# A change to a kernel

A Trainium2 kernel in raw Bass. Each change is traced through the code before it is run; then its result is given, and at the end why.

## The inputs

From the reference program:

~~~python
D_MODEL = 1024
BATCH = 1
SEQ = 128
DEPTH = 2
DEC_BATCH = 1
DEC_SEQ = 256
PAST_LEN = 128
GRID_W = 64
CHUNK = 128
EPS = 1e-6
A_GROUPS = 8
A_GROUP_DIM = 64
A_WIDTH = A_GROUPS * A_GROUP_DIM
B_HEADS = 8
B_QK_DIM = 64
B_V_DIM = 2 * B_QK_DIM
B_QK_WIDTH = B_HEADS * 2 * B_QK_DIM
B_WIDTH = B_HEADS * B_V_DIM
ROPE_THETA = 10000.0
ROPE_AXIS_DIM = B_QK_DIM // 2
ROPE_FREQS = ROPE_AXIS_DIM // 2
C_GROUPS = 4
C_GROUP_DIM = 128
C_WIDTH = C_GROUPS * C_GROUP_DIM
N_BRANCHES = 3
SPLIT_SIZES = (A_WIDTH, A_WIDTH, B_QK_WIDTH, B_QK_WIDTH, B_WIDTH, C_WIDTH, N_BRANCHES * D_MODEL)
IN_COLS = A_WIDTH * 2 + B_QK_WIDTH * 2 + B_WIDTH + C_WIDTH + N_BRANCHES * D_MODEL
N_EXPERTS = 16
N_EXPERT_GROUPS = 4
EXPERTS_PER_GROUP = N_EXPERTS // N_EXPERT_GROUPS
TOP_K = 2
D_EXPERT = 512
kernel_name = "hybrid_flow_prefix_diffattn_gmlp_fnet_moe"
_drawn_inputs = setup_inputs
def setup_inputs(seed: int = 0) -> dict:
    key = jax.random.key(seed)
    ks = iter(jax.random.split(key, 40))
    f32 = jnp.float32
    def nrm(shape, scale=1.0):
        return jax.random.normal(next(ks), shape, f32) * scale
    D = D_MODEL
    return {
        'x_prompt': nrm((BATCH, SEQ, D)),
        'x_sample': nrm((DEC_BATCH, DEC_SEQ, D)),
        'cache_k': nrm((DEC_BATCH, DEPTH, PAST_LEN, B_HEADS, 2 * B_QK_DIM)),
        'cache_v': nrm((DEC_BATCH, DEPTH, PAST_LEN, B_HEADS, B_V_DIM)),
        'c': nrm((DEC_BATCH, D)),
        'c_ctx': nrm((D,)),
        'w_mod': nrm((DEPTH, D, 6 * D), 0.1 * D ** -0.5),
        'b_mod': nrm((DEPTH, 6 * D), 0.02),
        'norm1_w': 1.0 + nrm((DEPTH, D), 0.02),
        'norm2_w': 1.0 + nrm((DEPTH, D), 0.02),
        'w_in': nrm((DEPTH, D, IN_COLS), D ** -0.5),
        'a_norm_w': 1.0 + nrm((DEPTH, A_WIDTH), 0.02),
        'a_w_s': nrm((DEPTH, A_GROUPS, CHUNK, CHUNK), CHUNK ** -0.5),
        'a_b_s': 1.0 + nrm((DEPTH, A_GROUPS, CHUNK), 0.1),
        'q_norm_w': 1.0 + nrm((DEPTH, B_QK_DIM), 0.02),
        'k_norm_w': 1.0 + nrm((DEPTH, B_QK_DIM), 0.02),
        'lambda_qk': nrm((DEPTH, 4, B_QK_DIM), 0.1),
        'subln_w': 1.0 + nrm((DEPTH, B_V_DIM), 0.02),
        'w_br_a': nrm((DEPTH, A_WIDTH, D), A_WIDTH ** -0.5),
        'w_br_b': nrm((DEPTH, B_WIDTH, D), B_WIDTH ** -0.5),
        'w_br_c': nrm((DEPTH, C_WIDTH, D), C_WIDTH ** -0.5),
        'w_out': nrm((DEPTH, D, D), D ** -0.5),
        'router_w': nrm((D, N_EXPERTS), D ** -0.5),
        'router_b': nrm((N_EXPERTS,), 0.01),
        'w_e_gate': nrm((DEPTH, N_EXPERTS, D, D_EXPERT), D ** -0.5),
        'w_e_up': nrm((DEPTH, N_EXPERTS, D, D_EXPERT), D ** -0.5),
        'w_e_down': nrm((DEPTH, N_EXPERTS, D_EXPERT, D), D_EXPERT ** -0.5),
    }
def setup_inputs(seed=0):
    import zlib
    import numpy as np
    out = dict(_drawn_inputs(seed))
    spreads = {}
    factors = {'cache_k': 3.346,
     'cache_v': 2.938,
     'norm1_w': 2.834,
     'norm2_w': 8.0,
     'a_norm_w': 8.0,
     'a_b_s': 8.0,
     'q_norm_w': 8.0,
     'k_norm_w': 2.8,
     'lambda_qk': 8.0,
     'subln_w': 8.0,
     'router_b': 6.254}
    for name, (base, spread) in spreads.items():
        noise = np.random.default_rng([zlib.crc32(name.encode()), seed]).standard_normal(out[name].shape)
        drawn = base * np.exp(spread * noise) if base else spread * noise
        out[name] = __import__('jax').numpy.asarray(drawn.astype(out[name].dtype))
    for name, factor in factors.items():
        out[name] = (out[name] * factor).astype(out[name].dtype)
    return out
~~~

## The kernel

This version passes the check below. Parts that the changes do not touch are left out, as marked.

~~~python
import math
import concourse.bass as bass
from concourse import mybir
F32 = mybir.dt.float32
F32R = mybir.dt.float32r
I32 = mybir.dt.int32
ACT = mybir.ActivationFunctionType
ALU = mybir.AluOpType
AX = mybir.AxisListType
P = 128
DEPTH = 2
D = 1024
NT = 3
T = NT * P
KD = D // P
# ... lines 16 to 21 left out
NE = 16
# ... lines 23 to 48 left out
for _name, _g, _s in BRANCHES[:2]:
    for _h in range(2):
        USES.append(("gate", _g, _h, 4))
        USES.append(("br", _name, _h, _s // 2))
USES += [("gate", BRANCHES[2][1], h, 4) for h in range(2)]
# ... lines 54 to 59 left out
def lay_stream():
# ... lines 61 to 68 left out
    for l in range(DEPTH):
        for i, n in enumerate(FIRST_ORDER if l == 0 else ()):
# ... lines 71 to 89 left out
PAIR_CHUNK = [c for c, (kind, _) in enumerate(CHUNKS) if kind == "pair"]
MOD_CHUNK = {which: c - 1 for c, (kind, which) in enumerate(CHUNKS) if kind == "mod"}
# ... lines 92 to 94 left out
MOD_COUNT = {(l, n, half): 2 * i + half + 1 for i, (l, n) in enumerate(BLOCKS) for half in range(2)}
def own_slot(l, n, half):
    if n in MOD_FRONT:
        return 4 + (MOD_AHEAD if l else FIRST_OWN).index((n, half)), l + 1
    if n in MOD_DENSE:
        return half, 5 * l + MOD_DENSE.index(n) + 1
# ... lines 101 to 108 left out
GATE_USES = [u for u, use in enumerate(USES) if use[0] == "gate"]
BR_USES = [u for u, use in enumerate(USES) if use[0] == "br"]
# ... lines 111 to 120 left out
AUX = R_YA + 4
R_YB = AUX
# ... lines 123 to 129 stand in the diff
PARTS_IN = ('gathered0', 'gathered1', 'parts_in2')
NO_TOKEN = 2 * T
COMBINED = 6
PER = dict(
# ... lines 134 to 143 left out
    qkT_acc=HEADS, qT_done=HEADS, kT_done=HEADS, score_acc=2 * HEADS, score_max=3 * HEADS,
    exp_done=3 * HEADS, diff_done=3 * HEADS, aT_acc=2 * HEADS, aT_copied=2 * HEADS,
# ... lines 146 to 152 stand in the diff
    comb_acc=COMBINED, comb_done=COMBINED, x_ready=NT,
    small_in=16 * 4, cache_in=16 * 2, kv_out=16 * 2, dft_in=16 * 3,
# ... lines 155 to 164 left out
def build(nc, io):
    sems = {}
    def sem(name):
        if name not in sems:
            sems[name] = nc.alloc_semaphore(name)
        return sems[name]
    def at(name, l, k):
        return l * PER[name] + CREDIT.get(name, 0) + k
    top = [(nc.sbuf_base + 63) // 64 * 64]
    def place(name, shape, dt, offset=None):
        size = 4 * math.prod(shape[1:])
        if offset is None:
            offset = top[0]
            top[0] += (size + 31) // 32 * 32
        return nc.alloc_sbuf_tensor_at(name, shape, dt, offset=offset)
# ... lines 180 to 183 left out
    x = place("x", [P, NT, D], F32)
# ... lines 185 to 197 left out
    gbc = place("gbc", [P, 2, 2, D], F32)
    side = gbc_at + 8 * D
# ... lines 200 to 202 left out
    merged = place("merged", [P, NT, D], F32, r_uv)
    xn = place("xn", [P, NT, D], F32, r_uv)
# ... lines 205 to 213 left out
    vv = place("vv", [P, NT, D], F32, r_vv)
# ... lines 215 to 220 left out
    junk = place("junk", [P, D], F32, r_yc)
    full = place("full", [P, 2, T], F32, r_yc + 4096)
    qsq = place("qsq", [P, D], F32, side + 4096)
# ... lines 224 to 242 left out
    h2 = place("h2", [P, NT, D], F32, r_qk)
    xg = place("xg", [P, 2, ROW], F32, r_qk + 12288)
    y = place("y", [P, NT, D], F32, r_vv)
# ... lines 246 to 248 left out
    oe_rows = [place("oe_row_even", [P, D], F32, r_ya), place("oe_row_odd", [P, D], F32, r_z)]
    y_second = [place("y_second0", [P, D], F32, gbc_at), place("y_second1", [P, D], F32, gbc_at + 4096),
                place("y_second2", [P, D], F32, r_z + 8192)]
    oes = [place("oe_even", [P, 2, D], F32R, r_ya), place("oe_odd", [P, 2, D], F32R, r_z)]
    oe = place("oe_over", [P, 2, D], F32R, r_ya + 8192)
    pickT1 = place("pickT_over", [P, NT, P], F32R, r_ya + 16384)
    eaT_last = place("eaT_last", [P, 2, 4, P], F32R, r_uv)
    sg = place("sg", [P, W], F32, r_kc)
    ae = place("ae", [P, W], F32, r_kc + 2048)
    rt = place("rt", [P, 8, 192], F32, r_z)
    ident = place("ident", [P, P], F32)
    tri = place("tri", [P, 2, P], F32, r_kc + 7168)
    iota = place("iota", [P, T], F32, r_f + 4096)
# ... lines 262 to 272 stand in the diff
    sel2 = place("sel2", [P, 2], F32)
    selb = place("selb", [P, 2, P], F32)
    rope0 = place("rope0", [P, 2, 2, P], F32, r_yc + 9216)
# ... lines 276 to 300 left out
    gate = place("gate", [P, NT, 2 * NE], F32)
    cnt = place("cnt", [P, 8], F32)
    flag = place("flag", [P, 2], I32)
    assert top[0] <= nc.sbuf_usable_end, (top[0], nc.sbuf_usable_end)
# ... lines 305 to 311 stand in the diff
    w_out = io["w_out"].rearrange("l k n -> (l k) n")
    w_br = {b: io["w_br_" + b].rearrange("l k n -> (l k) n") for b in "abc"}
    w_eg = io["w_e_gate"].rearrange("l e k n -> (l e k) n")
# ... lines 315 to 319 left out
        def link(self, ins):
            self.n += 1
            ins.then_inc(self.sem, 1)
            self.eng.wait_ge(self.sem, self.n)
# ... lines 324 to 342 left out
    def is_expert(e, n):
        return isinstance(e, int) and e == n
# ... lines 345 to 364 left out
    def sync_program(sp):
# ... lines 366 to 368 left out
        def load(c, src, row, col):
# ... lines 370 to 372 left out
            sp.dma_start(raw[:, c % RAW, :, :],
                         src[bass.ds(row, 2 * P), col:col + W].rearrange("(k p) n -> p k n", p=P)
                         ).then_inc(landed[c % RAW], 16)
        def load_mod(l, n, half):
            for i in range(2):
                load(MOD_CHUNK[l, n, half] + i, w_mod, l * D + half * W + 2 * P * i, n * W)
        def small_loads(l):
            rows = [(lamv[:, :, :], io["lambda_qk"][bass.ds(l, 1), :, :].broadcast_to([P, 4, DQ])),
                    (rope0[:, :, :, :], io["t_rope"]),
                    (anorm[:, :], io["a_norm_w"][bass.ds(l, 1), :].broadcast_to([P, W])),
                    (ws[:, :, :], io["a_w_s"][bass.ds(l, 1), :, :, :].rearrange("a g p q -> p (a g) q"))]
            for i, name in enumerate(("q_norm_w", "k_norm_w")):
                for m in range(MAPS):
                    sp.dma_start(qkn[:, i, m, :], io[name][bass.ds(l, 1), :].broadcast_to([P, DQ])
# ... lines 387 to 391 left out
        for i, n in enumerate(FIRST_ORDER):
# ... lines 393 to 399 left out
            for half in range(2):
                if in_own_buffer(0, n, half):
                    slot, _ = own_slot(0, n, half)
                    sp.dma_start(own[slot][:, :, :],
                                 w_mod[bass.ds(half * W, 4 * P), n * W:(n + 1) * W].rearrange("(k p) n -> p k n", p=P)
# ... lines 405 to 407 left out
        for l in range(DEPTH):
            p = DENSE0[l]
            for kind, which, half, pairs in USES:
                for k in range(pairs):
# ... lines 412 to 415 left out
                    if kind == "in":
                        load(c, w_in, l * D + 2 * P * k, which * W)
                    elif kind == "gate":
                        load(c, w_in, l * D + 2 * P * k, IN_COLS - 3 * D + which * D + half * W)
                    elif kind == "br":
                        load(c, w_br[which], l * pairs * 2 * P + 2 * P * k, half * W)
                    else:
                        load(c, w_out, l * D + 2 * P * k, half * W)
                    p += 1
                    i, odd = divmod(p - DENSE0[l] - CLEAR_AT, 2)
                    if 0 <= i < 6 and odd == 0:
                        sp.dma_start(part_rows[i * P:(i + 1) * P, :], io["t_zeros"].broadcast_to([P, D])).then_inc(sem("zeroed"), 16)
# ... lines 428 to 438 left out
            def load_up(e, i, q):
                place = expert_chunk(l, 0, q)[0]
                src = (w_eg, w_eu)[i // 4]
                sp.dma_start(raw[:, place, :, :],
                             src[bass.ds((l * NE + e) * D + i % 4 * 2 * P, 2 * P), :].rearrange("(p k) n -> p k n", k=2)
                             ).then_inc(landed[place], 16)
            def load_down(e, i, q):
                place = expert_chunk(l, 0, q)[0]
                if is_expert(e, NE - 1):
                    src = w_ed[bass.ds((l * NE + e) * W + i % 2 * 2 * P, 2 * P), i // 2 * W:(i // 2 + 1) * W].rearrange("(k p) n -> p k n", p=P)
                else:
                    src = w_ed[bass.ds((l * NE + e) * W + i * P, P), :].rearrange("p (k n) -> p k n", k=2)
# ... lines 451 to 458 left out
            def expert(e, k):
                last = is_expert(e, NE - 1)
# ... lines 461 to 467 left out
            def turn(e, b):
                for i in range(6):
                    sp.wait_ge(sem(f"over_dve{l}"), over_at("dve", e, b, OVER_DVE["pick"] if i == 0 else OVER_DVE[f"c{i - 1}"]))
                    src = (w_eg, w_eg, w_eu, w_eu, w_ed, w_ed)[i]
                    row = (l * NE + e) * (D if i < 4 else W) + (i % 2 * W if i < 4 else 0)
                    col = 0 if i < 4 else (i % 2) * W
                    sp.dma_start(raw[:, 0:2, :, :].rearrange("p c k n -> p (c k) n"), src[bass.ds(row, 4 * P), col:col + W].rearrange("(k p) n -> p k n", p=P)
# ... lines 475 to 481 left out
    def tensor_program(pe):
        T3 = ((0, 0), (0, 1), (1, 0))
        def mm3(out, act_hl, w_hl, start, stop):
            for n, (i, j) in enumerate(T3):
# ... lines 486 to 498 left out
        def mod_part(l, n, half, bank):
# ... lines 500 to 511 left out
            if n in GATES and half:
                pe.wait_ge(sem("brow_in"), 32 * (l + 1))
                last = pe.matmul(ps[0:32, bank, :], selb[0:1, 0, 0:32], brow[0:1, GATES.index(n), :], start=False, stop=True)
            last.then_inc(sem("mod_used"), 1)
        def turn_columns(l, n, slot, bank, at0):
            pe.wait_ge(sem("modrow_done"), BLOCKS.index((l, n)) + 1)
# ... lines 518 to 521 left out
        def spread_gate(l, n, slot, bank, g):
            if g == 0:
                pe.wait_ge(sem("modrow_done"), BLOCKS.index((l, n)) + 1)
            pe.matmul(ps[:, bank, :], selb[:, g, :], modrow[:, slot, :], start=True, stop=True
                      ).then_inc(sem("gate_acc"), 1)
        def gates_before(l, n, g):
            return 2 * GATE_BLOCKS.index((l, n)) + g
# ... lines 529 to 531 left out
        def block_part(blocks, n, half):
            i = [m for _, m in blocks].index(n)
            l = blocks[i][0]
            if i >= 2 and half == 0:
                pe.wait_ge(sem("modrow_done"), BLOCKS.index((l, n)) - 1)
            mod_part(l, n, half, i % 2)
        def block_columns(blocks, n):
            i = [m for _, m in blocks].index(n)
            turn_columns(blocks[i][0], n, i % 2, 5, 8 * n)
        def block_gate(blocks, n, g, bank=2):
            i = [m for _, m in blocks].index(n)
# ... lines 543 to 545 left out
        def front_columns(n):
            turn_columns(0, n, FIRST_ORDER.index(n) % 2, 5, 8 * n)
        for half in range(2):
# ... lines 549 to 558 left out
        for l in range(DEPTH):
# ... lines 560 to 587 left out
            def bank_free(prev, t):
                if prev < FIRST_BR:
                    pe.wait_ge(sem("in_evac"), at("in_evac", l, prev + 1))
                elif prev in GATE_USES:
                    pe.wait_ge(sem("gate_evac"), at("gate_evac", l, 3 * GATE_USES.index(prev) + t + 1))
                else:
                    pe.wait_ge(sem("br_evac"), at("br_evac", l, 3 * BR_USES.index(prev) + t + 1))
            def dense():
                p = DENSE0[l]
                for u, (kind, which, half, pairs) in enumerate(USES[:-1]):
# ... lines 598 to 671 left out
            def beside_dense(p):
# ... lines 673 to 698 left out
                elif p == 64:
                    mod_part(l, 5, 0, 7)
                    mod_part(l, 5, 1, 7)
                    pe.wait_ge(sem("gate_evac"), at("gate_evac", l, 3 * GATE_USES.index(AFTER) + 3))
# ... lines 703 to 829 left out
            for h in range(HEADS):
                if h and h % 2 == 0:
                    pump(2 if h == 4 else 1)
                if h < 2:
                    if h == 0:
                        pe.wait_ge(sem("modrow_done"), BLOCKS.index((l, 5)) + 1)
# ... lines 836 to 1090 left out
            for u, (t, half) in enumerate(LAST_UNITS):
                if t == 0:
                    pe.wait_ge(sem("out_ready"), at("out_ready", l, 2 + half))
                if LAST_BANKS[u] in LAST_BANKS[:u]:
                    pe.wait_ge(sem("comb_done"), at("comb_done", l, LAST_BANKS.index(LAST_BANKS[u]) + 1))
# ... lines 1096 to 1100 left out
    def scalar_program(act):
        chain = Chain(act, "act_chain")
        link = chain.link
# ... lines 1104 to 1128 left out
        def gate_row(l, n, bank, g):
            act.wait_ge(sem("gate_acc"), 2 * GATE_BLOCKS.index((l, n)) + g + 1)
            act.activation(gbc[:, n // 10, g, (n % 2) * W:(n % 2 + 1) * W], ps[:, bank, :], ACT.Copy
                           ).then_inc(sem("gate_done"), 1)
        def mod_columns(l, n, bank):
            act.wait_ge(sem("col_acc"), COL_BLOCKS.index((l, n)) + 1)
            o = 8 * (n - MOD_DENSE[0])
            act.activation(mcol[:, o:o + 8], ps[:, bank, 0:8], ACT.Copy).then_inc(sem("mcol_done"), 1)
        def block_row(blocks, n):
            i = [m for _, m in blocks].index(n)
            if i >= 2 and blocks[i - 2][1] not in GATES:
                act.wait_ge(sem("col_acc"), COL_BLOCKS.index(blocks[i - 2]) + 1)
# ... lines 1141 to 1159 left out
        for l in range(DEPTH):
# ... lines 1161 to 1236 left out
            def evac(u):
# ... lines 1238 to 1241 left out
                if kind == "gate":
                    n = GATE_USES.index(u)
# ... lines 1244 to 1283 left out
            if l == 0:
                act.wait_ge(sem("const_in"), 16 * N_CONST)
                act.wait_ge(sem("rw_zero"), 4)
                act.activation(tokens_r[:, :, :], tokens[:, :, :], ACT.Copy)
# ... lines 1288 to 1327 left out
            for dst, name in ((kc, "cache_k"), (vc, "cache_v")):
                act.dma_start(dst[:, :, :], io[name][0, bass.ds(l, 1), :, :, :].rearrange("a s h d -> s (a h) d")
# ... lines 1330 to 1360 left out
            act.dma_start(io["new_v"][0, bass.ds(l, 1), :, :, :].rearrange("a s h d -> s (a h) d"),
                          vv[:, 0, :].rearrange("p (h d) -> p h d", h=HEADS)).then_inc(sem("kv_out"), 16)
            act.wait_ge(sem("qk_normed"), at("qk_normed", l, 1))
            act.dma_start(io["new_k"][0, bass.ds(l, 1), :, :, :].rearrange("a s h d -> s (a h) d"),
# ... lines 1365 to 1420 left out
            for i in range(2):
                n = GATES[2 * i]
                act.dma_start(brow[0:1, 2 * i:2 * i + 2, :],
                              io["b_mod"][bass.ds(l, 1), n * W:(n + 2) * W].rearrange("a (n w) -> a n w", w=W)
# ... lines 1425 to 1482 left out
            def row_copy(i):
                t, half = i // 2, i % 2
                base = 6 if t == 1 else 2
                act.wait_ge(sem("back_acc"), at("back_acc", l, i + 1))
# ... lines 1487 to 1493 stand in the diff
            if more:
                block_row(blocks, 1)
# ... lines 1496 to 1511 left out
                block_row(blocks, 3)
            else:
# ... lines 1514 to 1521 stand in the diff
            else:
                gate_row(l, 11, 1, 1)
            def expert_hi(e, q):
                place, value = expert_chunk(l, e, q)
                act.wait_ge(landed[place], value)
                if isinstance(e, int) and e == 0 and q < RING:
                    act.wait_ge(sem("pair_used"), MOE0[l] - (MOE0[l] - 1 - q) % RING)
                elif not (isinstance(e, int) and e == 0 and q < RING_MOE):
# ... lines 1530 to 1539 left out
            def act_hi(count, dst=eaT):
                act.wait_ge(sem("eT_acc"), at("eT_acc", l, 1) + count)
                act.activation(dst[:, 0, :, :], ps[:, 0, :].rearrange("p (k n) -> p k n", k=4), ACT.Copy
                               ).then_inc(sem("eT_hi"), 1)
            def out_row(e, k):
                act.wait_ge(sem("pair_used"), used_at(l, e, HEAD + 11))
                if not (isinstance(e, int) and e < 2):
                    name = f"scattered{k % 2}"
                    act.wait_ge(sem(name), (e - k % 2) * 8 + at(name, l, 0))
                act.activation(oe_rows[k % 2][:, :].rearrange("p (b n) -> p b n", b=2), ps[:, 4:6, :], ACT.Identity,
                               scale=slot_gate[:, k % 4:k % 4 + 1]).then_inc(sem("out_hi"), 1)
            def out_hi(k, pair):
                act.wait_ge(sem("pair_used"), pair)
                act.wait_ge(sem("scattered0"), at("scattered0", l, 16 * LOOSE // 2))
                act.activation(oes[k % 2][:, 0, :].rearrange("p (b n) -> p b n", b=2), ps[:, 4:6, :], ACT.Identity,
                               scale=slot_gate[:, k % 4:k % 4 + 1]).then_inc(sem("out_hi"), 1)
            def expert(e, k):
                late = isinstance(e, int)
                if is_expert(e, NE - 1):
                    out_hi(k + 3, used_at(l, e, HEAD - 1))
                    return
                if not is_expert(e, 0):
                    out_row(e - 1, k + 3)
                expert_hi(e, 14)
                act_hi(e)
                for q in (15, 16, 17):
                    expert_hi(e, q)
                gate_part(e, used_at(l, e, HEAD + 3))
                expert_hi(e, 18)
                expert_hi(e, 19)
                if not (late and e + 2 >= NE):
                    rows_hi(at("X_acc", l, 4) + e, k + 2)
                for q in range(20, 24 if is_expert(e, NE - 2) else 26):
                    expert_hi(e, q)
                if is_expert(e, NE - 2):
                    act_hi(NE - 1, eaT_last)
            expert_hi(0, 0)
            if more:
                gate_row(l, 10, 2, 1)
            for half in range(2):
                act.wait_ge(sem("X_acc"), at("X_acc", l, 1 + half))
                act.activation(xeT[:, 0, 0, 4 * half:4 * half + 4, :], ps[:, 3 + half, :].rearrange("p (k n) -> p k n", k=4), ACT.Copy
# ... lines 1582 to 1597 left out
            for half in range(2):
                act.wait_ge(sem("pair_used"), used_at(l, NE - 1, HEAD + 1 + 2 * half))
                act.activation(oes[1][:, 0, half * W:(half + 1) * W], ps[:, 6 + half, :], ACT.Identity,
                               scale=slot_gate[:, k:k + 1]).then_inc(sem("out_hi"), 1)
# ... lines 1602 to 1627 left out
    def gpsimd_program(pool):
        def low_parts(first, end):
            for p in range(first, end):
                if LOW[p][0] == "lo_pool":
# ... lines 1632 to 1640 stand in the diff
        pool.memset(mask[:, NT, :], 0.0).then_inc(sem("rw_zero"), 1)
        for l in range(DEPTH):
            low_parts(DENSE0[l], MOE0[l])
            pool.dma_start(table_slots, no_token[:, :]).then_inc(sem("table"), 16)
            last_row = pool.to_reg(T - 1)
            last_slot = pool.to_reg(P * NE - 1)
            def fetch_rows(e, k):
                if e < PICKED:
                    pool.wait_ge(sem("idx_ready"), at("idx_ready", l, 1) + e)
                    index = slot_index[:, e:e + 1]
                else:
                    pool.wait_ge(sem("xe_ready"), at("xe_ready", l, e))
                    index = slot_table[:, e, 0:1]
# ... lines 1654 to 1663 stand in the diff
                                        oe_rows[k % 2][:, :], None,
                                        bounds_check=last_part, oob_is_err=False).then_inc(sem(name), 16)
            last_part = pool.to_reg(2 * T - 1)
# ... lines 1667 to 1669 left out
            pool.wait_ge(sem("table"), at("table", l, 16))
            pool.wait_ge(sem("slot_done"), at("slot_done", l, 2))
            for t in range(NT):
                for s in range(2):
                    pool.indirect_dma_start(table_rows[:, :],
                                            bass.IndirectOffsetOnAxis(ap=table_row[:, t, s:s + 1], axis=0),
                                            table_data[:, t, s, :], None,
                                            bounds_check=last_slot, oob_is_err=False).then_inc(sem("table"), 16)
            fetch_rows(2, 2)
            pool.wait_ge(sem("table"), at("table", l, 16 * (2 * NT + 1)))
            pool.dma_start(slot_table[:, :, :].rearrange("p e c -> p (e c)"), table_slots).then_inc(sem("table"), 16)
            pool.wait_ge(sem("table"), at("table", l, 16 * (2 * NT + 2)))
# ... lines 1682 to 1687 left out
            for t in range(NT):
                both = part_rows[2 * P * t:2 * P * (t + 1), :].rearrange("(p s) n -> p s n", s=2)
                for s, dst in enumerate((y[:, t, :], y_second[t][:, :])):
# ... lines 1691 to 1694 left out
    def vector_program(dve):
        chain = Chain(dve, "dve_chain")
        link = chain.link
# ... lines 1698 to 1712 left out
        def columns(l, i):
            if i == 0:
                dve.wait_ge(sem("col_acc"), COL_BLOCKS.index((l, 3)) + 1)
# ... lines 1716 to 1726 left out
        for l in range(DEPTH):
            def aux(r):
                return ps[:, 6 + r % 2, :]
            def tile_mean(n):
                t = n % NT
                dve.wait_ge(sem("sumsq"), at("sumsq", l, n + 1))
                if n < NT:
                    dve.tensor_scalar(st[:, 3 + t:4 + t], st[:, t:t + 1], 1.0 / D, EPS, ALU.mult, ALU.add
                                      ).then_inc(sem("meansq"), 1)
                else:
                    dve.tensor_scalar(st[:, 3 + t:4 + t], st[:, t:t + 1], st[:, 12 + t:13 + t], 1.0 / D, ALU.add, ALU.mult
# ... lines 1738 to 1743 left out
            def norm_cols(which, r0):
                def low(j):
                    dve.wait_ge(sem("hT_hi"), at("hT_hi", l, which * KD + j + 1))
                    dve.sem_inc(sem("aux_free"), 1)
                    dve.tensor_tensor(hTl[:, j, :], full[:, j % 2, :], hTh[:, j, :].bitcast(F32), ALU.subtract
# ... lines 1749 to 1766 left out
            def split_lo(out, hi_part, r, name, n, ready):
                dve.wait_ge(sem(name), at(name, l, n + 1))
                dve.tensor_tensor(out, aux(r)[:, 0:T], hi_part.bitcast(F32), ALU.subtract
# ... lines 1770 to 1789 left out
            dve.tensor_reduce(lam[:, 0:2], lamv[:, 0:4:2, :], AX.X, ALU.add).then_inc(sem("lam_dot"), 1)
# ... lines 1791 to 1801 left out
            def sums(s):
                three = slice(s * NT, (s + 1) * NT)
                for t in range(NT):
                    i = s * NT + t
                    dve.wait_ge(sem("qk_sumsq"), at("qk_sumsq", l, i + 1))
                    dve.tensor_reduce(qst[:, i, :], qsq[:, :].rearrange("p (n d) -> p n d", d=DQ), AX.X, ALU.add
# ... lines 1808 to 1866 left out
            link(dve.tensor_tensor(lam[:, 4:5], lam[:, 3:4], lam[:, 2:3], ALU.subtract))
            dve.tensor_tensor(lam[:, 5:6], lam[:, 4:5], laminit[:, l, 0:1], ALU.subtract
# ... lines 1869 to 1920 left out
            def maxima(h):
                for t in (1, 0, 2):
# ... lines 1923 to 1929 left out
                    link(dve.tensor_reduce(mx[:, t, :], src, AX.X, ALU.max))
# ... lines 1931 to 1957 left out
            for t in range(NT):
                dve.wait_ge(sem("o_sq"), at("o_sq", l, t + 1))
                dve.tensor_reduce(qst[:, t, 0:8], o_sq[:, t, :].rearrange("p (h d) -> p h d", h=HEADS), AX.X, ALU.add
# ... lines 1961 to 1971 left out
            for h in range(HEADS):
                r = R_YB + h
                dve.wait_ge(sem("yb_hi"), at("yb_hi", l, h + 1))
                dve.scalar_tensor_tensor(ybT[:, h, 1, :], aux(r)[:, 0:T], subc[:, 0:1], ybT[:, h, 0, :].bitcast(F32),
                                         ALU.mult, ALU.subtract).then_inc(sem("aux_free"), 1)
                dve.wait_ge(sem("aux_free"), at("aux_free", l, r + 1))
                dve.sem_inc(sem("yb_ready"), 1)
            def merged_lo(k):
                r = R_MERGED + k
                dve.wait_ge(sem("mT_hi"), at("mT_hi", l, k + 1))
                dve.scalar_tensor_tensor(mT[:, 1, k, :], aux(r)[:, 0:T], 0.5, mT[:, 0, k, :].bitcast(F32),
                                         ALU.mult, ALU.subtract).then_inc(sem("aux_free"), 1)
# ... lines 1984 to 2006 left out
            link(dve.tensor_scalar(st[:, 12:15], st[:, 12:15], D * EPS, None, ALU.add))
# ... lines 2008 to 2031 left out
            sb, selv, gt, eq = rt[:, 0, 0:48], rt[:, 1, 0:48], rt[:, 2, :], rt[:, 3, :]
            rank, pair, grank, wgt, den = rt[:, 4, 0:48], rt[:, 5, 0:12], rt[:, 5, 16:28], rt[:, 6, 0:48], rt[:, 7, 0:6]
            link(dve.tensor_tensor(sb.rearrange("p (t e) -> p t e", t=NT), s_r[:, :, :],
                                   rb[:, :].unsqueeze(1).to_broadcast([P, NT, NE]), ALU.add))
            def ranks(vals, out, n):
# ... lines 2037 to 2041 left out
                dve.tensor_tensor(gv, vj, vi, ALU.is_gt)
# ... lines 2043 to 2045 left out
                link(dve.tensor_reduce(out.rearrange("p (g i) -> p g i", i=EG), gv, AX.X, ALU.add))
# ... lines 2047 to 2049 left out
            link(dve.tensor_reduce(pair, wgt.rearrange("p (g i) -> p g i", i=EG), AX.X, ALU.add))
# ... lines 2051 to 2059 left out
            link(dve.tensor_reduce(sb.rearrange("p (g i) -> p g i", i=EG), g4, AX.X, ALU.add))
            link(dve.tensor_copy(gate[:, :, NE:2 * NE], sb.rearrange("p (t e) -> p t e", t=NT)))
            link(dve.tensor_tensor(wgt, s_r[:, :, :].rearrange("p t e -> p (t e)"), m48, ALU.mult))
            link(dve.tensor_reduce(den[:, 0:3], wgt.rearrange("p (t e) -> p t e", t=NT), AX.X, ALU.add))
            link(dve.reciprocal(den[:, 3:6], den[:, 0:3]))
            dve.tensor_tensor(gate[:, :, 0:NE], wgt.rearrange("p (t e) -> p t e", t=NT),
                              den[:, 3:6].unsqueeze(2).to_broadcast([P, NT, NE]), ALU.mult).then_inc(sem("gate_ready"), 1)
            dve.wait_ge(sem("gate_ready"), at("gate_ready", l, 1))
# ... lines 2068 to 2071 left out
            link(dve.tensor_reduce(cnt[:, 0:1], ps[:, 4, 48:64], AX.X, ALU.max))
            dve.tensor_scalar(flag[:, 0:1], cnt[:, 0:1], float(P - SLOT_BASE), None, ALU.is_gt).then_inc(sem("flag_ready"), 1)
            dve.sem_inc(sem("slot_done"), 1)
            def expert_lo(e, q):
                if q % PAIRS_EXPERT in POOL_Q:
                    return
                dve.wait_ge(sem("hi_done"), used_at(l, e, q))
                dve.tensor_tensor(wxl[:, q % RING_MOE, :, :], raw[:, expert_chunk(l, 0, q)[0], :, :],
                                  wxh[:, q % RING_MOE, :, :].bitcast(F32), ALU.subtract).then_inc(sem("lo_dve"), 1)
            def make_pick(e, k):
                for t in range(NT):
                    ins = dve.tensor_scalar(pick[:, k % 2, t, :], iota[:, 0:P], slot[:, t, bass.ds(e, 1)], None, ALU.is_equal)
                ins.then_inc(sem("pick_ready"), 1)
            def slot_rows(e, k, out):
                dve.wait_ge(sem("idx_acc"), at("idx_acc", l, 1) + e)
                dve.tensor_scalar(slot_index[:, k % 4:k % 4 + 1], out[:, 0:1], float(NO_TOKEN), None, ALU.add)
                dve.tensor_scalar(slot_token[:, k % 4, :], out, float(NO_TOKEN), None, ALU.add).then_inc(sem("idx_ready"), 1)
            def turned_pick(e, k):
                dve.wait_ge(sem("table"), at("table", l, 16 * (2 * NT + 2)))
                link(dve.tensor_copy(slot_token[:, k, 0:1], slot_table[:, e, 0:1]))
# ... lines 2092 to 2105 stand in the diff
                dve.wait_ge(sem("silu_done"), at("silu_done", l, 1) + count)
                dve.wait_ge(sem("pair_used"), pair)
                dve.tensor_tensor(ae[:, :], ps[:, 3, :], sg[:, :], ALU.mult).then_inc(sem("a_done"), 1)
            def act_lo(count, dst=eaT):
                dve.wait_ge(sem("eT_hi"), at("eT_hi", l, 1) + count)
                dve.tensor_tensor(dst[:, 1, :, :], ps[:, 0, :].rearrange("p (k n) -> p k n", k=4),
                                  dst[:, 0, :, :].bitcast(F32), ALU.subtract).then_inc(sem("eT_ready"), 1)
            def out_lo(count, k):
                dve.wait_ge(sem("out_hi"), at("out_hi", l, 1) + count)
                dve.scalar_tensor_tensor(oes[k % 2][:, 1, :].rearrange("p (b n) -> p b n", b=2), ps[:, 4:6, :],
                                         slot_gate[:, k % 4:k % 4 + 1],
                                         oes[k % 2][:, 0, :].bitcast(F32).rearrange("p (b n) -> p b n", b=2),
                                         ALU.mult, ALU.subtract).then_inc(sem("out_ready"), 1)
            def expert(e, k):
                late = isinstance(e, int)
                more_picks = not (late and e + 3 >= NE)
                if is_expert(e, NE - 1):
                    out_lo(e - 1, k + 3)
# ... lines 2124 to 2129 stand in the diff
                for q in range(17, 20):
                    expert_lo(e, q)
                if not (late and e + 2 >= NE):
                    rows_lo(e + 2, k + 2, at("xe_hi", l, 4) + e)
                expert_lo(e, 20)
                gated(e + 1, used_at(l, e, HEAD + 7))
                expert_lo(e, 21)
                if is_expert(e, NE - 2):
                    turned_pick(e, k)
                for q in range(22, 24 if is_expert(e, NE - 2) else 26):
                    expert_lo(e, q)
                if is_expert(e, NE - 2):
                    act_lo(NE - 1, eaT_last)
            dve.wait_ge(sem("flag_ready"), at("flag_ready", l, 1))
            dve.wait_ge(sem("slot_done"), at("slot_done", l, 1))
            dve.wait_ge(sem("iota_in"), 16 * (l + 1))
            make_pick(0, 0)
            make_pick(1, 1)
            slot_rows(0, 0, ps[:, 6, 0:2])
            slot_rows(1, 1, ps[:, 7, 0:2])
            make_pick(2, 2)
            if l == 0:
                for s in range(2):
                    dve.tensor_scalar(table_data[:, :, s, 0], tokens_r[:, :, 0].bitcast(F32), float(NO_TOKEN), None, ALU.add)
                    dve.tensor_scalar(table_data[:, :, s, 1], tokens_r[:, :, 1].bitcast(F32), float(NO_TOKEN + s), None, ALU.add)
# ... lines 2155 to 2160 stand in the diff
            link(dve.tensor_reduce(rt[:, 3, 3:6], second3, AX.X, ALU.add))
            dve.tensor_tensor(table_row[:, :, 0], rt[:, 3, 0:3], rt[:, 3, 3:6], ALU.subtract)
            link(dve.tensor_copy(table_row[:, :, 1], rt[:, 3, 3:6]))
            dve.sem_inc(sem("slot_done"), 1)
            if l + 1 < DEPTH:
                columns(l + 1, 0)
# ... lines 2167 to 2174 stand in the diff
                expert_lo(0, 1 + half)
            expert_lo(0, 3)
            expert_lo(0, 4)
            slot_rows(2, 2, ps[:, 0, 0:2])
            for q in range(5, 9):
                expert_lo(0, q)
            rows_lo(1, 1, at("xe_hi", l, 3))
            gated(0, used_at(l, 0, 7))
            for q in range(9, 14):
                expert_lo(0, q)
# ... lines 2185 to 2190 left out
            def turn(e, b):
# ... lines 2192 to 2196 left out
                def chunk(i):
                    wait_act(OVER_ACT[f"c{i}"])
                    dve.tensor_tensor(wl[:, 0:2, :, :], raw[:, 0:2, :, :],
                                      wh[:, 0:2, :, :].bitcast(F32), ALU.subtract
                                      ).then_inc(over_dve, 1)
                dve.tensor_scalar(cnt[:, 2:5], slot[:, :, bass.ds(e, 1)].rearrange("p t a -> p (t a)"),
                                  float(-P * b), None, ALU.add).then_inc(sem(f"over_col{l}"), 1)
                dve.tensor_copy(cnt[:, 5:8], gate[:, :, bass.ds(e, 1)].rearrange("p t a -> p (t a)")
# ... lines 2205 to 2210 left out
                dve.tensor_tensor(xeT1[:, 1, :, :], ps[:, 0:2, :].rearrange("p b (k n) -> p (b k) n", k=4),
                                  xeT1[:, 0, :, :].bitcast(F32), ALU.subtract).then_inc(over_dve, 1)
# ... lines 2213 to 2218 left out
                dve.tensor_tensor(ae[:, :], ps[:, 3, :], sg[:, :], ALU.mult).then_inc(over_dve, 1)
                wait_act(OVER_ACT["a_hi"])
                dve.tensor_tensor(eaT[:, 1, :, :], ps[:, 5, :].rearrange("p (k n) -> p k n", k=4),
                                  eaT[:, 0, :, :].bitcast(F32), ALU.subtract).then_inc(over_dve, 1)
# ... lines 2223 to 2225 left out
                dve.tensor_tensor(oe[:, 1, :].rearrange("p (b n) -> p b n", b=2), ps[:, 0:2, :],
                                  oe[:, 0, :].bitcast(F32).rearrange("p (b n) -> p b n", b=2), ALU.subtract
# ... lines 2228 to 2238 left out
            def last_lo(half):
                dve.wait_ge(sem("out_hi"), at("out_hi", l, NE + half))
                cols = slice(half * W, (half + 1) * W)
                dve.scalar_tensor_tensor(oes[1][:, 1, cols], ps[:, 6 + half, :], slot_gate[:, k:k + 1],
                                         oes[1][:, 0, cols].bitcast(F32), ALU.mult, ALU.subtract).then_inc(sem("out_ready"), 1)
# ... lines 2244 to 2246 left out
            for u, (t, half) in enumerate(LAST_UNITS):
# ... lines 2248 to 2259 left out
    o_sq = place("o_sq", [P, NT, D], F32, r_z)
# ... lines 2261 to 2288 left out
def tables():
# ... lines 2290 to 2295 left out
    t["t_tokens"] = np.stack([(s * np.arange(T, dtype=f) - NO_TOKEN).reshape(NT, P).T for s in (1, 2)], 2).copy()
    t["t_zeros"] = np.zeros((1, D), f)
# ... lines 2298 to 2323 left out
def kernel(**inputs):
# ... lines 2325 to 2332 left out
    for name, a in arrays.items():
        io[name] = nc.dram_tensor(name, a.shape, F32, kind="ExternalInput").ap()
    for name, shape in _OUTS:
        io[name] = nc.dram_tensor(name, shape, F32, kind="ExternalOutput").ap()
# ... lines 2337 to 2339 left out
~~~

## The check

Each version is built for the chip and then run in the instruction-level simulator with its race detector on. The run must end, and the outputs must be finite and agree with the reference within bounds. A version can fail by a data race, a semaphore race, a deadlock, NaN or inf, wrong values, a read of memory that it has not written, or a refusal by the build. The simulator fills memory that was never written with NaN and refuses most reads of bytes that still belong to an earlier tile. The race detector takes semaphore waits and drains, with what follows from them, as order. Queue order serves between TensorE's matmuls and transposes, except in the row-tile case below; on another engine it does not order a compute instruction's write after an earlier compute instruction's read, whatever the distance. It also counts as data races, when nothing orders them, two engines on one PSUM bank and 32-partition quadrant, reads included; two matmuls from different row tiles of one tiling mode into one bank and quadrant; and two Pool instructions in which different Q7 cores both read or both write the same 16 partitions, the cores being counted from each operand's start partition. A wait on an engine's compute instruction covers its earlier compute instructions. Most reads of SBUF or PSUM bytes last written under another tensor's name are refused, padding included.

## Change 1, to the kernel above

~~~diff
--- before.py
+++ after.py
@@ -123,7 +123,7 @@
 R_MERGED = R_YB + HEADS
 R_NORM2 = R_MERGED + KD
 AUX_ROUNDS = R_NORM2
-ROW = D + 2 * NE
+ROW = D
 CLEAR_AT = 20
 LOOSE = NE - 2
 PICKED = 3
@@ -146,7 +146,7 @@
     o_acc=HEADS, o_copied=HEADS, o_sq=NT, o_summed=NT, o_meansq=1, o_root=1, o_normed=1,
     yb_hi=HEADS, yb_ready=HEADS, merged_done=6, mT_hi=KD, mT_ready=KD, x_mid=NT,
     logit_acc=1, logit_copied=1, score_done=1, mask_done=1, slot_acc=1, slot_done=2, flag_ready=1,
-    h2_copied=NT, h2_out=16 * (NT + 1), gate_ready=1,
+    h2_copied=NT, h2_out=16 * NT, gate_ready=1,
     pick_ready=PICKED, idx_acc=PICKED, idx_ready=PICKED, table=16 * (2 * NT + 2), pickT_ready=2, scattered0=16 * LOOSE // 2, scattered1=16 * LOOSE // 2, zeroed=16 * 6, parts_in2=16 * 2, parts_added=NT, X_acc=NE + 1, xe_hi=NE + 1, xe_ready=NE + 1,
     gathered0=16 * NE // 2 + 32, gathered1=16 * NE // 2 + 32, silu_done=NE,
     a_done=NE, eT_acc=NE, eT_hi=NE, eT_ready=NE, out_hi=NE + 1, out_ready=3,
@@ -262,11 +262,10 @@
     tokens = place("tokens", [P, NT, 2], F32, r_yc + 11264)
     tokens_r = place("tokens_r", [P, NT, 2], F32R)
     slot_token = place("slot_token", [P, 4, 2], F32)
-    slot_dest = place("slot_dest", [P, 4], I32)
-    slot_table = place("slot_table", [P, NE, 2], I32)
-    no_token = place("no_token", [P, NE * 2], I32)
+    slot_table = place("slot_table", [P, NE, 4], I32)
+    no_token = place("no_token", [P, NE * 4], I32)
     table_row = place("table_row", [P, NT, 2], I32)
-    table_data = place("table_data", [P, NT, 2, 2], I32)
+    table_data = place("table_data", [P, NT, 2, 4], I32)
     slot_index = place("slot_index", [P, 4], I32)
     slot_gate = place("slot_gate", [P, 4], F32)
     rank_tri = place("rank_tri", [P, EG, EG], F32)
@@ -305,7 +304,7 @@
     ps = nc.alloc_psum_tensor("ps", [P, 8, W], F32)
     h2_rows = nc.dram_tensor("h2_rows", (T, ROW), F32).ap()
     part_rows = nc.dram_tensor("part_rows", (2 * T, D), F32).ap()
-    table_rows = nc.dram_tensor("table_rows", (P * NE, 2), I32).ap()
+    table_rows = nc.dram_tensor("table_rows", (P * NE, 4), I32).ap()
     table_slots = table_rows.rearrange("(p e) c -> p (e c)", e=NE)
     w_mod = io["w_mod"].rearrange("l k n -> (l k) n")
     w_in = io["w_in"].rearrange("l k n -> (l k) n")
@@ -1487,7 +1486,7 @@
                 act.activation(h2[:, t, half * W:(half + 1) * W], ps[:, base + half, :], ACT.Copy).then_inc(sem("row_copied"), 1)
                 if half:
                     act.wait_ge(sem("row_copied"), at("row_copied", l, i + 1))
-                    act.dma_start(h2_rows[t * P:(t + 1) * P, 0:D], h2[:, t, :]).then_inc(sem("h2_out"), 16)
+                    act.dma_start(h2_rows[t * P:(t + 1) * P, :], h2[:, t, :]).then_inc(sem("h2_out"), 16)
             tile_front(0)
             block_row(blocks, 0 if more else 10)
             tile_front(1)
@@ -1514,8 +1513,6 @@
                 gate_row(l, 11, 1, 0)
             row_copy(4)
             row_copy(5)
-            act.wait_ge(sem("gate_ready"), at("gate_ready", l, 1))
-            act.dma_start(h2_rows[:, D:ROW].rearrange("(t p) e -> p t e", p=P), gate[:, :, :]).then_inc(sem("h2_out"), 16)
             if more:
                 block_row(blocks, 10)
                 gate_row(l, 10, 2, 0)
@@ -1632,9 +1629,9 @@
                     pool.wait_ge(sem("hi_done"), p + 1)
                     pool.tensor_tensor(wl[:, p % RING, :, :], raw[:, PAIR_CHUNK[p] % RAW, :, :],
                                        wh[:, p % RING, :, :].bitcast(F32), ALU.subtract).then_inc(sem("lo_pool"), 1)
-        pool.memset(ae[:, 0:2 * NE], float(NO_TOKEN)).then_inc(sem("rw_zero"), 1)
+        pool.memset(ae[:, 0:4 * NE], float(NO_TOKEN)).then_inc(sem("rw_zero"), 1)
         pool.wait_ge(sem("rw_zero"), 1)
-        pool.tensor_copy(no_token[:, :], ae[:, 0:2 * NE]).then_inc(sem("rw_zero"), 1)
+        pool.tensor_copy(no_token[:, :], ae[:, 0:4 * NE]).then_inc(sem("rw_zero"), 1)
         pool.wait_ge(sem("rw_zero"), 2)
         pool.memset(cs[:, :, :], 0.0).then_inc(sem("cs_zero"), 1)
         pool.memset(rw32[:, :, :], 0.0).then_inc(sem("rw_zero"), 1)
@@ -1654,10 +1651,10 @@
                 pool.indirect_dma_start(xg[:, k % 2, :], None, h2_rows[:, :],
                                         bass.IndirectOffsetOnAxis(ap=index, axis=0),
                                         bounds_check=last_row, oob_is_err=False).then_inc(sem(f"gathered{k % 2}"), 16)
-            pool.wait_ge(sem("h2_out"), at("h2_out", l, 16 * (NT + 1)))
+            pool.wait_ge(sem("h2_out"), at("h2_out", l, 16 * NT))
             def scatter_rows(e, k):
                 name = f"scattered{k % 2}"
-                index = slot_dest[:, e:e + 1] if e < PICKED else slot_table[:, e, 1:2]
+                index = slot_table[:, e, 1:2]
                 pool.wait_ge(sem("out_hi"), at("out_hi", l, 1) + e)
                 pool.indirect_dma_start(part_rows[:, :],
                                         bass.IndirectOffsetOnAxis(ap=index, axis=0),
@@ -2092,14 +2089,11 @@
                 dve.tensor_scalar(pickT[:, k % 2, :, :].rearrange("p t n -> p (t n)"), iota[:, :], slot_token[:, k, 0:1], None,
                                   ALU.is_equal).then_inc(sem("pickT_ready"), 1)
             def own_gate(e, k):
-                dve.tensor_copy(slot_gate[:, k % 4:k % 4 + 1], xg[:, k % 2, bass.ds(e + D, 1)])
-                if not (isinstance(e, int) and e < PICKED):
-                    return
-                dve.tensor_scalar(slot_dest[:, k % 4:k % 4 + 1], xg[:, k % 2, bass.ds(e + (D + NE), 1)], 0.5,
-                                  slot_token[:, k % 4, 1:2], ALU.is_gt, ALU.add)
+                dve.tensor_copy(slot_gate[:, k % 4:k % 4 + 1], slot_table[:, bass.ds(e, 1), 2:3].rearrange("p a b -> p (a b)").bitcast(F32))
             def rows_lo(e, k, count):
                 dve.wait_ge(sem("xe_hi"), count)
-                own_gate(e, k)
+                if not is_expert(e, 1):
+                    own_gate(e, k)
                 dve.tensor_tensor(xeT[:, k % 2, 1, :, :], ps[:, 0:2, :].rearrange("p b (k n) -> p (b k) n", n=P),
                                   xeT[:, k % 2, 0, :, :].bitcast(F32), ALU.subtract).then_inc(sem("xe_ready"), 1)
             def gated(count, pair):
@@ -2124,6 +2118,10 @@
                     turned_pick(e, k)
                     return
                 expert_lo(e, 14)
+                if is_expert(e, 0):
+                    dve.wait_ge(sem("table"), at("table", l, 16 * (2 * NT + 2)))
+                    own_gate(0, 0)
+                    own_gate(1, 1)
                 act_lo(e)
                 expert_lo(e, 15)
                 expert_lo(e, 16)
@@ -2155,6 +2153,12 @@
             place3, first3, second3 = [rt[:, i, 0:48].rearrange("p (t e) -> p t e", t=NT) for i in range(3)]
             link(dve.scalar_tensor_tensor(place3, slot[:, :, :], float(NE), iota[:, 0:NE].unsqueeze(1).to_broadcast([P, NT, NE]),
                                           ALU.mult, ALU.add))
+            gate_2nd = rt[:, 4, 0:48].rearrange("p (t e) -> p t e", t=NT)
+            gate_1st = rt[:, 5, 0:48].rearrange("p (t e) -> p t e", t=NT)
+            link(dve.tensor_tensor(gate_2nd, gate[:, :, 0:NE], gate[:, :, NE:2 * NE], ALU.mult))
+            link(dve.tensor_tensor(gate_1st, gate[:, :, 0:NE], gate_2nd, ALU.subtract))
+            for s, g in enumerate((gate_1st, gate_2nd)):
+                link(dve.tensor_reduce(table_data[:, :, s, 2].bitcast(F32), g, AX.X, ALU.add))
             link(dve.tensor_tensor(first3, place3, mask[:, 0:NT, :], ALU.mult))
             link(dve.tensor_tensor(second3, first3, gate[:, :, NE:2 * NE], ALU.mult))
             link(dve.tensor_reduce(rt[:, 3, 0:3], first3, AX.X, ALU.add))
@@ -2167,8 +2171,6 @@
             expert_lo(0, 0)
             for half in range(2):
                 dve.wait_ge(sem("xe_hi"), at("xe_hi", l, 1 + half))
-                if half == 0:
-                    own_gate(0, 0)
                 s = slice(4 * half, 4 * half + 4)
                 dve.tensor_tensor(xeT[:, 0, 1, s, :], ps[:, 3 + half, :].rearrange("p (k n) -> p k n", k=4),
                                   xeT[:, 0, 0, s, :].bitcast(F32), ALU.subtract).then_inc(sem("xe_ready"), 1)
~~~

### Trace

1. The hunks in order.
- `ROW = D`: `xg` becomes [P,2,1024], `h2_rows` (384,1024).
- `h2_out` per layer goes from 64 to 48.
- `slot_dest` removed. `slot_table` [P,16,4], `no_token` [P,64], `table_data` [P,3,2,4], all I32.
- `table_rows` (2048,4) in DRAM.
- The ACT `h2` store now names the whole row.
- The ACT wait on `gate_ready` and the DMA of `gate` into `h2_rows` are removed.
- Pool memset and copy widen to 64 columns of `ae` and `no_token`.
- Pool waits on `h2_out` for 48.
- `scatter_rows` always indexes with `slot_table[:, e, 1:2]`.
- `own_gate` reads `slot_table[:, e, 2]` as F32; `rows_lo` skips it for expert 1.
- `expert(0)` on DVE waits on `table` and runs `own_gate(0,0)`, `own_gate(1,1)`.
- New DVE ops write `rt[:,4]`, `rt[:,5]` and `table_data[:,:,s,2]`.
- The early `own_gate(0,0)` is removed.

2. `h2_out`. Three stores of 16 per layer give 48; PER is 48; Pool waits 48 at l=0 and 96 at l=1. The counts agree. The removed `gate_ready` wait on ACT guarded the removed DMA's read of `gate`; the printed ACT lines hold no other read of `gate`. DVE keeps `dve.wait_ge(sem("gate_ready"), at("gate_ready", l, 1))` before its own new reads of `gate`.

3. Space. `slot_table` grows 128 to 256 B, `no_token` 128 to 256 B, `table_data` 48 to 96 B (64 to 96 after rounding), `slot_dest` frees 32 B: net +256 B. The total cannot be formed from the printed lines. `xg` shrinks inside its region.

4. Who writes each column of `table_data` [P,3,2,4]? It is placed with no offset, so no other tensor shares its bytes.
- Column 0: `dve.tensor_scalar(table_data[:, :, s, 0], ...)` under `if l == 0`, s = 0, 1.
- Column 1: `dve.tensor_scalar(table_data[:, :, s, 1], ...)`, same block.
- Column 2: the new `tensor_reduce(table_data[:, :, s, 2].bitcast(F32), g, ...)`, every layer.
- Column 3: no line in the diff and no printed line. An unseen writer is excluded by shape: in the passing version the last dimension was 2, so no unchanged line can name index 3. An unchanged whole-tensor memset would have had no purpose, both old columns being fully written, and none is printed.
Per partition, elements 3, 7, 11, 15, 19, 23 (byte offsets 12, 28, 44, 60, 76, 92) are never written.

5. Who reads them? The Pool scatter, unchanged in text:
`pool.indirect_dma_start(table_rows[:, :], ...ap=table_row[:, t, s:s + 1]..., table_data[:, t, s, :], None, ...)`.
The `:` now spans four elements, 16 bytes per partition. At l=0, t=0, s=0 it reads bytes 0..15 of every partition, and 12..15 are unwritten. The same holds for all six trips up to t=2, s=1 (bytes 80..95, with 92..95 unwritten). Is it gated by anything that might never arrive? It waits `table` ≥ 16 (the `no_token` fill) and `slot_done` ≥ 2, the second increment coming from `dve.sem_inc(sem("slot_done"), 1)` after the linked `tensor_copy`. The new ops before it are self-linked only, so it arrives. The read of never-written SBUF happens on every schedule in layer 0.

6. What does that read lead to? The check names a read of unwritten memory, padding included, as a failure. If the simulator instead only supplies the NaN fill, the bytes travel as int32 into `table_rows[:, 3]` and back into `slot_table[:, :, 3]`. Readers of `slot_table` use columns 0 (`fetch_rows`, `turned_pick`), 1 (`scatter_rows`) and 2 (`own_gate`). Column 3 reaches no output, so in that case this fault is silent. Whether DMA source reads are flagged is a simulator matter; the Trainium skill does not say.

7. The new DVE ops. `rt[:,4,0:48]` held `rank`, `rt[:,5,0:28]` held `pair` and `grank`; is the overwrite ordered after their readers? Those are earlier DVE ops in the routing block, and later linked instructions (`link(dve.reciprocal(...))`, the `gate_ready` wait) cover them. `gate_2nd` is linked before `gate_1st` reads it, and both before the reduces. Operands: SBUF, partition 0 start, 128 partitions, output [P,3] F32 with step 8 elements, 4-byte aligned. At l=1 the write of column 2 follows layer 0's scatter reads through DVE's wait on `table` ≥ 128 in layer 0. Values: `gate[:,:,NE:]` already serves as a 0/1 multiplier in `second3`, so s=0 carries the first expert's gate and s=1 the second's, matching `table_row[:,:,0]` = total minus second and `table_row[:,:,1]` = second.

8. `table` count: 16 (fill) + 96 (six scatters) + 16 (read back) = 128 = PER. DVE's new wait asks 128 at l=0, 256 at l=1. Can it deadlock? Pool's path to the read back passes `fetch_rows(2, 2)`, which needs `idx_ready` ≥ 3 from `slot_rows(2, 2, ...)`, issued on DVE before `expert(0)`. Pool then reads back before its expert loop. Pool lines 1682 to 1687 and any `POOL_Q` low parts come after or are left out; the printed part shows no cycle.

9. `slot_gate` writes against ACT reads. `own_gate(0,0)` and `own_gate(1,1)` write columns 0 and 1, then `act_lo(0)` increments `eT_ready`. ACT reads column 0 in `out_row(0, ·)` inside `expert(1)` after `pair_used` at `used_at(l,0,HEAD+11)`, the down-projection matmuls of expert 0, which consume `eaT` low part from `act_lo(0)`. The PE wait is left out; the data dependence of `eaT[:,1]` requires it, and a wait on that DVE instruction covers the earlier copies. Column 2 is written in `rows_lo(2, ·)` later in `expert(0)`, after the `table` wait. At l=1, columns 0 and 1 are written later than before, so the order after layer 0's ACT reads is no weaker.

10. `scatter_rows` for e = 0, 1, 2 now reads `slot_table`; Pool waited `table` ≥ 128 before its expert loop. Column 1 holds 2·token + s for filled slots and 768 for empty ones, above `last_part` = 767 and skipped. Empty slots take gate bits 768 as a float, a finite subnormal; those rows are skipped or meet zero picks in `pickT`. Layer 1's overwrite of `slot_table` against DVE's layer 0 gate reads is ordered by Pool's wait on `slot_done` at l=1, a later DVE increment.

11. Pool start: `memset(ae[:,0:64])`, wait, `tensor_copy`, wait; each core stays on its 16 partitions, and `rw_zero` still counts 4. All 64 elements of `no_token` are written before the fill DMA.

12. Weighing. Counts, waits and values close. The one fault certain on every schedule is the scatter's read of `table_data[:, t, s, 3]`, which nothing writes, first met at layer 0, t=0, s=0. The forecast is a stop on a read of unwritten memory. A pass remains possible if the fill is merely copied as int32 into a column nobody uses.

Verdict before the run: it reads memory that it has not written, or goes out of bounds (chance of passing: 30 in 100).

### Result

The version read memory that it had not written, or went out of bounds.

~~~text
RuntimeError: Attempt to read data for sbuf tensor table_data_134 (id: 91) accessed memory that's partially uninitialized
~~~

## Trying a fix

Step 5 already found this fault. The message names `table_data_134`, an SBUF tensor whose last dimension the change made 4; "partially uninitialized" matches step 4's unwritten index 3 within the four-element span of `table_data[:, t, s, :]`. The message prints no offset.

~~~diff
--- before.py
+++ after.py
@@ -2151,4 +2151,5 @@
                     dve.tensor_scalar(table_data[:, :, s, 0], tokens_r[:, :, 0].bitcast(F32), float(NO_TOKEN), None, ALU.add)
                     dve.tensor_scalar(table_data[:, :, s, 1], tokens_r[:, :, 1].bitcast(F32), float(NO_TOKEN + s), None, ALU.add)
+                    dve.tensor_copy(table_data[:, :, s, 3], tokens_r[:, :, 1].bitcast(F32))
             place3, first3, second3 = [rt[:, i, 0:48].rearrange("p (t e) -> p t e", t=NT) for i in range(3)]
             link(dve.scalar_tensor_tensor(place3, slot[:, :, :], float(NE), iota[:, 0:NE].unsqueeze(1).to_broadcast([P, NT, NE]),
~~~

The two new copies fill index 3 for all three tiles and both values of `s`. They stand before the linked operations and the second `slot_done` increment, so each scatter finds 16 written bytes. Layer 1 keeps them. No count or space total changes, and no printed reader uses column 3. The remaining risk is a hidden fault in the gate path that the stopped run never reached, such as the order of `slot_gate` writes; the traced waits make that less likely. Chance of passing: 84 in 100.

The patched version passed the check.

The run confirms that column 3 of `table_data` lacked only a writer, and that the simulator finds no second fault in the gate path; no chip ran the patched version. The patch only quiets the check: two copies in layer 0 write the column before all scatters, with no added wait, and by the printed code the outputs are the same with or without them. It gives up nothing of the change. The column's values reach no output through printed lines.

## Why change 1 failed

The rule comes from the check and the run: most reads that cover unwritten bytes are refused. This DMA is the only printed reader of `table_data`, so a DMA source seems to be included. Before the change, the same `:` spanned two columns, and the `if l == 0` block wrote both.

By the code, only the checker objects: the filler bytes travel in whole rows to a column that no printed line picks out. A chip run of this version: not run.

The trace in hindsight. Steps 4 and 5 decided it, and they hold. Step 6 misplaces the words “padding included”, which the check says of bytes last written under another tensor's name, not of unwritten memory. The result settles the doubt of steps 6 and 12: the simulator refuses a partly unwritten read of this tensor, even though column 3 is unused. Step 8 rested on left-out Pool lines, step 9 on a left-out TensorE wait, and step 7 on partly left-out routing lines; the patched version keeps those changed lines as they are and passes in the simulator. The trace named no second fault.

To carry over. When a tensor's last dimension is widened, list the writer of every new index and look for unchanged readers that take that dimension with `:`. A padding column is read by such a DMA and needs a write before it.
